# A change to a kernel

A Trainium2 kernel in raw Bass. Each change is traced through the code before it is run; then its result is given, and at the end why.

## The inputs

From the reference program:

~~~python
D_MODEL = 1024
BATCH = 1
SEQ = 512
DEPTH = 2
CHUNK = 64
RMS_EPS = 1e-6
SSM_GROUP = 16
SSM_WIDTH = D_MODEL // 4
SSM_GROUPS = SSM_WIDTH // SSM_GROUP
SSM_STATE = 64
GMLP_HEADS = 4
GMLP_HEAD_DIM = 64
GMLP_WIDTH = GMLP_HEADS * GMLP_HEAD_DIM
GMLP_BLOCK = 128
ATT_HEADS = 8
ATT_HEAD_DIM = 64
ATT_WIDTH = ATT_HEADS * ATT_HEAD_DIM
KV_RANK = 128
IDX_HEADS = 4
IDX_DIM = 64
TOPK_MAX = 256
Q_BLOCK = 128
MIX_WIDTH = SSM_WIDTH + GMLP_WIDTH + ATT_WIDTH
IN_SIZES = (SSM_WIDTH, GMLP_WIDTH, GMLP_WIDTH, ATT_WIDTH, KV_RANK, IDX_HEADS * IDX_DIM, IDX_DIM, IDX_HEADS)
IN_WIDTH = sum(IN_SIZES)
IN_SPLITS = [sum(IN_SIZES[:i + 1]) for i in range(len(IN_SIZES) - 1)]
PEER_HEADS = 8
PEER_KEY_DIM = 128
PEER_N_KEYS = 128
PEER_N_EXPERTS = PEER_N_KEYS * PEER_N_KEYS
PEER_TOPK = 16
PEER_TOKEN_BLOCK = 128
kernel_name = "hybrid_s5_gmlp_dsa_peer_adaln"
~~~

The reference program's inputs, by name, type and shape:

~~~text
x: float32 [1, 512, 1024]
c: float32 [1, 1024]
norm1_g: float32 [2, 1024]
norm2_g: float32 [2, 1024]
w_mod: float32 [2, 1024, 6144]
b_mod: float32 [2, 6144]
w_in: float32 [2, 1024, 1732]
ssm_a_re_log: float32 [2, 16, 64]
ssm_a_im: float32 [2, 16, 64]
ssm_b_re: float32 [2, 16, 64, 16]
ssm_b_im: float32 [2, 16, 64, 16]
ssm_c_re: float32 [2, 16, 16, 64]
ssm_c_im: float32 [2, 16, 16, 64]
ssm_d: float32 [2, 256]
ssm_log_dt: float32 [2, 16]
ssm_w_glu: float32 [2, 256, 256]
ssm_b_glu: float32 [2, 256]
gmlp_w_sp: float32 [2, 4, 128, 128]
gmlp_b_sp: float32 [2, 4, 128]
kv_norm_g: float32 [2, 128]
w_uk: float32 [2, 8, 64, 128]
w_uv: float32 [2, 8, 128, 64]
w_out: float32 [2, 1024, 1024]
peer_w_q: float32 [2, 1024, 1024]
peer_k1: float32 [2, 128, 64]
peer_k2: float32 [2, 128, 64]
peer_u: float32 [2, 16384, 1024]
peer_v: float32 [2, 16384, 1024]
final_g: float32 [1024]
~~~

## The kernel

This version passes the check below. Parts that the changes do not touch are left out, as marked.

~~~python
import math
from contextlib import ExitStack
import numpy as np
import concourse.bass as bass
from concourse import mybir
F32 = mybir.dt.float32
I32 = mybir.dt.int32
U32 = mybir.dt.uint32
ALU = mybir.AluOpType
ACT = mybir.ActivationFunctionType
AXX = mybir.AxisListType.X
D = 1024
T = 128
SEQ = 512
NB = SEQ // T
DEPTH = 2
KT = D // 128
EPS = 1e-6
IN_W = 1732
# ... lines 20 to 25 left out
PAR_W, RAW_W = 2820, 288
NC = 4 * 16 + 12 * 4
NR = 8
NSTEP = T // 4
HS, HE = NSTEP // 2, HK // 2
NWM = 4
WML = 31 + 33 * 16
MOD_EARLY = 4
# ... lines 34 to 37 left out
C_V, C_Q, C_CKV, C_QI, C_KI, C_WI = 512, 768, 1280, 1408, 1664, 1728
GROUPS = [(0, 512), (512, 512), (1024, 512), (1536, IN_W - 1536)]
SHIFT1, SCALE1, GATE1, SHIFT2, SCALE2, GATE2 = range(6)
# ... lines 41 to 58 stand in the diff
    n = (DOTS_FIRST if is_first(b) else DOTS)[stage]
    return n if i is None else n[i]
def mix_by(b, stage, i=None):
    n = (MIX_FIRST if is_first(b) else MIX)[stage]
    return n if i is None else n[i]
NAMES = """x_in idx_moved bsp_in ss1 h_ready hT_ps hT_sb proj_ps proj_sb ki_cached bu_ps bu_used prods y_ps glu_in glu_th
yg_ready z_ps z_th vn_ready ckvn_ready g_ps mix_ready ckvT_ps ckv_cached sc_ps relu_sb qa_ps qa_sb
# ... lines 66 to 72 stand in the diff
        def sb(name, cols, dt=F32, rows=128):
            return ctx.enter_context(nc.sbuf_tensor(name, [rows, cols], dt))
        def ps(name, cols):
            return ctx.enter_context(nc.psum_tensor(name, [128, cols], F32))
        ringU = [sb(f"ringU{i}", D) for i in range(NR)]
        ringV = [sb(f"ringV{i}", D) for i in range(NR)]
        wm = [sb(f"wm{i}", WML) for i in range(2)]
        wring = [sb(f"wring{i}", KT * 512) for i in range(2)]
        modb = sb("modb", 6 * D)
        wk = sb("wk", 4 * D)
        xs, hh, hT = sb("xs", D), sb("hh", D), sb("hT", D)
        mixT = sb("mixT", D)
        pr = sb("pr", 3 * 512 + 260)
        h2g, g2g = sb("h2g", D), sb("g2g", D)
        cosT, sinT = sb("cosT", D), sb("sinT", D)
        BBre, BBim = sb("BBre", 256), sb("BBim", 256)
        nCre, crep = sb("nCre", 256), sb("crep", KT * 32)
# ... lines 90 to 97 left out
        sums = sb("sums", 128)
        ones = sums[0:1, :]
# ... lines 100 to 108 left out
        raw, c_in = wk[:, 0:RAW_W], wk[:, 280:288]
        iota16 = sb("iota16", 16)
        cols = sb("cols", 64)
        it = sb("it", 16, I32)
        state = sb("state", 16)
        py = ps("py", D)
# ... lines 115 to 120 stand in the diff
        def col(i, n=1):
            return cols[:, i:i + n]
        SS1, RS1, SS2, RS2, B128, LIMP, PCOL, HALF = range(8)
        V5, R5, MU, DEN, NM, RD, WSC, CACT = 9, 14, 19, 23, 31, 39, 47, 55
        S = {n: ctx.enter_context(nc.semaphore(n)) for n in NAMES}
        nums = sorted(s.num for s in S.values())
# ... lines 127 to 137 left out
        def legs(eng, leg):
            for n in range(2 * NB + 2):
                l, b = divmod(n, NB)
                mixers = n < 2 * NB
                leg(min(l, 1), b if mixers else None, mixers, LANDU * (n - 1) if 1 <= n <= 2 * NB else None,
                    divmod(n - 2, NB) if n >= 2 else None, n)
        def tiles(n):
            return (HE if n == 1 else 0), LANDV * (n - 1) - LANDV // 2
        def parameter_loads(eng, l):
            eng.dma_start(par[:, :], A["par"][l]).then_inc(S["par_in"], 16)
            eng.dma_start(hh[:, :], A["norm1_g"][l].partition_broadcast(128),
# ... lines 149 to 151 left out
        def _(pool):
            pool.memset(ident[:, :], 0.0).then_inc(consts, 1)
            pool.memset(sums[:, :], 0.0).then_inc(consts, 1)
# ... lines 155 to 165 left out
            for p in range(0, 128, 32):
                pool.wait_ge(consts, 11 + p // 32)
                pool.memset(sums[p:p + 1, :], 1.0).then_inc(consts, 1)
# ... lines 169 to 216 left out
        def _(a):
            a.wait_ge(consts, 19)
            def leg(l, b, mixers, u, v_, g):
# ... lines 220 to 238 left out
                def squashed(half):
                    a.wait_ge(S["act_pre"], half + 1)
                    a.activation(wts[:, half * HE:(half + 1) * HE], wts[:, half * HE:(half + 1) * HE], ACT.Tanh,
                                 scale=GELU_S).then_inc(S["act_th"], 1)
                def turned(half, src):
                    a.wait_ge(S["wT_ps"], half + 1)
                    a.activation(wT[half][:, :], src, ACT.Copy).then_inc(S["wT_sb"], 1)
                    a.wait_ge(S["wT_sb"], half + 1)
                    if half == 0:
                        most[0] = NSTEP // NWM
                def copy(dst, src, sem):
                    a.activation(dst, src, ACT.Copy).then_inc(S[sem], 1)
                def modulation(n0, n1):
                    for m in range(n0, n1, 2):
                        for n in (m, m + 1):
                            a.wait_ge(S["part_ps"], 4 * (n + 1))
                            copy(hT[:, (n % 2) * 512:(n % 2 + 1) * 512], pw[:, (n % 2) * 512:(n % 2 + 1) * 512], "part_sb")
                        for n in (m, m + 1):
# ... lines 257 to 265 stand in the diff
                    a.wait_ge(S["x_in"], 16)
                    a.activation(pr[:, 512:1536], xs[:, :], ACT.Square, accum_out=col(SS1)).then_inc(S["ss1"], 1)
                    columns(mix_by(b, "start"))
                    for n in range(2):
                        a.wait_ge(S["hT_ps"], n + 1)
                        copy(hT[:, n * 512:(n + 1) * 512], pj[n][:, :], "hT_sb")
                    for n in range(4):
                        a.wait_ge(S["proj_ps"], n + 1)
                        wide = 512 if n < 3 else 260
                        copy(pr[:, n * 512:n * 512 + wide], pj[n % 2][:, 0:wide], "proj_sb")
# ... lines 276 to 283 stand in the diff
                    columns(mix_by(b, "states"))
# ... lines 285 to 291 stand in the diff
                    columns(mix_by(b, "gated"))
                    a.wait_ge(S["z_ps"], 1)
# ... lines 294 to 300 stand in the diff
                        a.wait_ge(S["sc_ps"], h + 1)
                        a.activation(wk[:, 2048 + h * 512:2048 + h * 512 + W], pw[:, h * 512:h * 512 + W],
                                     ACT.Relu).then_inc(S["relu_sb"], 1)
                    for n in range(2):
                        a.wait_ge(S["qa_ps"], n + 1)
                        for i in range(4):
                            a.activation(hh[:, n * 512 + i * 128:n * 512 + (i + 1) * 128], pj[n][:, i * 128:(i + 1) * 128], ACT.Copy,
                                         scale=AHD ** -0.5 / SLOPES[2 * i + n]).then_inc(S["qa_sb"], 1)
                    columns(mix_by(b, "picked"))
                    def evac_p(h):
# ... lines 311 to 313 left out
                        copy(hT[:, (h % 2) * 512:(h % 2) * 512 + W], pj[h % 2][:, 0:W], "pt_sb")
                        if h in (3, 7):
# ... lines 316 to 318 left out
                            copy(pr[:, (h // 4) * 512:(h // 4 + 1) * 512], pw[:, 1024:1536], "o_sb")
                    for h in range(AH):
# ... lines 321 to 328 left out
                        if u is not None and h == turnover(b) + 2:
                            turned(0, pw[:, 1536:1664])
                        columns(mix_by(b, "heads", h))
# ... lines 332 to 335 left out
                    copy(mixT[:, 512:1024], pw[:, 1536:2048], "yc_sb")
                    columns(mix_by(b, "values"))
                    a.wait_ge(S["x1_ready"], 2)
# ... lines 339 to 344 stand in the diff
                    columns(mix_by(b, "queries", 0))
                    for n in range(2):
                        a.wait_ge(S["pq_ps"], n + 1)
                        copy(pr[:, n * 512:(n + 1) * 512], pj[n][:, :], "pq_sb")
                        if n == 0:
# ... lines 350 to 357 stand in the diff
                    if u is not None:
                        squashed(0)
                        turned(0, pw[:, 1536:1664])
                if u is not None:
# ... lines 362 to 364 left out
                    turned(1, pj[1][:, 0:128])
# ... lines 366 to 368 left out
        def _(t):
            t.wait_ge(consts, 15)
            def leg(l, b, mixers, u, v_, g):
# ... lines 372 to 374 left out
                def mix(n):
                    if v_ is None and u is None:
                        return
                    while done[0] < min(n, NSTEP if u is not None else HS):
# ... lines 379 to 386 left out
                        for c in range(2):
                            for j in range(4):
                                at = 31 + 33 * (NWM * j + i) - m % HS
                                mm = t.matmul(py[32 * j:32 * j + 32, c * 512:(c + 1) * 512], wm[e % 2][:, at:at + 32],
                                              ringV[(4 * m + j) % NR][:, c * 512:(c + 1) * 512],
                                              start=m == HS, stop=m == HS - 1)
                                if c == 1:
                                    mm.then_inc(S["mixed"], 1)
                        done[0] += 1
                def weights_turned(dst, half):
                    t.wait_ge(S["w_ready"], half + 1)
                    for lo in (0, 64):
                        mm = t.matmul(dst[lo:lo + 64, :], wts[:, half * HE:(half + 1) * HE], ident[:, :], start=True, stop=True)
                    mm.then_inc(S["wT_ps"], 1)
                def turn(dst, src, last=None):
                    m = t.transpose(dst, src, ident[:, :])
                    if last:
                        m.then_inc(S[last], 1)
                wn = [0]
# ... lines 406 to 412 stand in the diff
                    return wring[n % 2]
                def modulation(m):
                    for n in (m, m + 1):
                        wt = weights()
                        if n >= 2:
                            t.wait_ge(S["part_sb"], n - 1)
                        at = (n % 2) * 512
                        for k in range(KT):
                            j = k % 4
                            mm = t.matmul(pw[32 * j:32 * j + 32, at:at + 512], crep[:, k * 32:(k + 1) * 32],
                                          wt[:, k * 512:(k + 1) * 512], start=k < 4, stop=k >= 4)
                            if k >= 4:
                                mm.then_inc(S["part_ps"], 1)
                    for n in (m, m + 1):
                        t.wait_ge(S["part_sb"], n + 1)
                        if n >= 2:
                            t.wait_ge(S["mod_sb"], n - 1)
                        at = 1024 + (n % 2) * 512
                        t.matmul(pw[:, at:at + 512], sums[:, :], hT[:, (n % 2) * 512:(n % 2 + 1) * 512], start=True, stop=False)
# ... lines 432 to 441 stand in the diff
                            modulation(m)
                    mix(mix_by(b, "start"))
                    t.wait_ge(S["h_ready"], 1)
                    for k in range(KT):
                        turn(pj[k // 4][:, (k % 4) * 128:(k % 4 + 1) * 128], hh[:, k * 128:(k + 1) * 128],
                             "hT_ps" if k % 4 == 3 else None)
                    t.wait_ge(S["hT_sb"], 2)
                    def across(dst, wt, gc, c0, width, last=None):
                        for k in range(KT):
                            mm = t.matmul(dst, wt[:, k * gc + c0:k * gc + c0 + width], hT[:, k * 128:(k + 1) * 128],
                                          start=k == 0, stop=k == KT - 1)
                        return mm
                    def along(dst, wt, gc, c0, width):
                        for k in range(KT):
                            mm = t.matmul(dst, hT[:, k * 128:(k + 1) * 128], wt[:, k * gc + c0:k * gc + c0 + width],
                                          start=k == 0, stop=k == KT - 1)
                        return mm
                    wt = weights()
                    for f in range(4):
                        mm = across(pj[0][:, f * 128:(f + 1) * 128], wt, 512, f * 128, 128)
                    mm.then_inc(S["proj_ps"], 1)
                    mix(mix_by(b, "projected", 0))
                    wt = weights()
                    along(pj[1][:, 0:256], wt, 512, 0, 256)
                    for f in range(2):
                        mm = across(pj[1][:, 256 + f * 128:384 + f * 128], wt, 512, 256 + f * 128, 128)
                    mm.then_inc(S["proj_ps"], 1)
                    def injected():
                        t.wait_ge(S["proj_sb"], 1)
                        for ri, BB in enumerate((BBre, BBim)):
                            for j in range(2):
                                for q in range(4):
                                    mm = t.matmul(pw[:, q * 512 + ri * 256 + j * 128:q * 512 + ri * 256 + (j + 1) * 128],
                                                  BB[32 * q:32 * q + 32, j * 128:(j + 1) * 128],
                                                  pr[32 * q:32 * q + 32, j * 128:(j + 1) * 128], start=True, stop=True)
                        mm.then_inc(S["bu_ps"], 1)
                    if not is_first(b):
# ... lines 479 to 481 left out
                    mix(mix_by(b, "projected", 1))
                    wt = weights()
                    for f in range(2):
                        across(pj[0][:, f * 128:(f + 1) * 128], wt, 512, f * 128, 128)
                    along(pj[0][:, 256:384], wt, 512, 256, 128)
                    across(pj[0][:, 384:512], wt, 512, 384, 128).then_inc(S["proj_ps"], 1)
                    mix(mix_by(b, "projected", 2))
                    wt = weights()
                    gc = GROUPS[3][1]
                    t.wait_ge(S["proj_sb"], 2)
                    across(pj[1][:, 0:128], wt, gc, 0, 128)
                    across(pj[1][0:64, 128:256], wt, gc, 128, 64)
                    across(pj[1][64:128, 128:256], wt, gc, 128, 64)
                    along(pj[1][:, 256:260], wt, gc, 192, 4).then_inc(S["proj_ps"], 1)
# ... lines 496 to 502 stand in the diff
                        t.wait_ge(S["bb_in"], 2)
# ... lines 504 to 510 stand in the diff
                        for q in range(4):
                            m = q * 2 + j
                            dst = pj[0][32 * q:32 * q + 32, j * 128:(j + 1) * 128]
                            cs = slice(j * 128 + 32 * q, j * 128 + 32 * q + 32)
# ... lines 515 to 521 stand in the diff
                    t.wait_ge(S["bsp_in"], 16)
                    t.wait_ge(S["ki_cached"], 1)
                    for h in range(4):
                        dst = pj[1][64 * (h % 2):64 * (h % 2) + 64, (h // 2) * 128:(h // 2 + 1) * 128]
                        t.matmul(dst, wk[:, 1024 + h * 64:1088 + h * 64], wsT[:, h * 128:(h + 1) * 128], start=True, stop=False)
                        mm = t.matmul(dst, ones[0:1, 0:64], bsp[0:1, h * 128:(h + 1) * 128], start=False, stop=True)
                    mm.then_inc(S["g_ps"], 1)
# ... lines 529 to 535 stand in the diff
                    for jo in range(2):
                        for ji in range(2):
                            mm = t.matmul(pj[0][:, 256 + jo * 128:384 + jo * 128],
# ... lines 539 to 545 stand in the diff
                    W = seen(b)
                    for h in range(IH if b > 0 else 0):
                        lo = 64 * (h % 2)
                        at = 1408 if h < 2 else 1536
                        t.matmul(pw[:, h * 512:h * 512 + W], pr[lo:lo + 64, at:at + 128], kiT_all[lo:lo + 64, 0:W],
# ... lines 551 to 553 left out
                    for n in range(2):
                        for i in range(4):
                            at = 768 + i * 128 if i < 2 else 1024 + (i - 2) * 128
                            mm = t.matmul(pj[n][:, i * 128:(i + 1) * 128], wuk[64 * n:64 * n + 64, i * 128:(i + 1) * 128],
                                          pr[64 * n:64 * n + 64, at:at + 128], start=True, stop=True)
                        mm.then_inc(S["qa_ps"], 1)
                    mix(mix_by(b, "picked"))
# ... lines 561 to 563 left out
                    def logits(h):
# ... lines 565 to 567 left out
                        t.matmul(pw[:, (h % 2) * 512:(h % 2) * 512 + W], q, ckvT_all[:, 0:W],
                                 start=True, stop=True).then_inc(S["lg_ps"], 1)
                    def values(h):
# ... lines 571 to 579 left out
                        for s in range(b + 1):
                            mm = t.matmul(pw[:, 1024 + (h % 4) * 128:1152 + (h % 4) * 128], ckv_all[:, s * 128:(s + 1) * 128],
                                          hT[:, (h % 2) * 512 + s * 128:(h % 2) * 512 + (s + 1) * 128], start=s == 0, stop=s == b)
                        mm.then_inc(S["o_ps"], 1)
                    logits(0)
                    for h in range(AH):
                        if h + 1 < AH:
                            logits(h + 1)
                        if h >= 1:
                            values(h - 1)
                        if u is not None and h == turnover(b) + 2:
                            weights_turned(pw[:, 1536:1664], 0)
                        mix(mix_by(b, "heads", h))
                    values(AH - 1)
# ... lines 594 to 596 left out
                    for h in range(AH):
                        mm = t.matmul(pw[64 * (h % 2):64 * (h % 2) + 64, 1536 + (h // 2) * 128:1664 + (h // 2) * 128],
                                      wuv[:, h * 64:(h + 1) * 64], pr[:, h * 128:(h + 1) * 128], start=True, stop=True)
                    mm.then_inc(S["yc_ps"], 1)
                    mix(mix_by(b, "values"))
                    t.wait_ge(S["yc_sb"], 1)
                    for n in range(2):
                        wt = weights()
                        for k in range(KT):
                            mm = t.matmul(pj[n][:, :], mixT[:, k * 128:(k + 1) * 128], wt[:, k * 512:(k + 1) * 512],
# ... lines 607 to 612 stand in the diff
                             "h2T_ps" if k % 4 == 3 else None)
                    mix(mix_by(b, "h2"))
                    t.wait_ge(S["h2T_sb"], 2)
                    for n in range(2):
                        wt = weights()
                        for f in range(4):
                            mm = across(pj[n][:, f * 128:(f + 1) * 128], wt, 512, f * 128, 128)
                        mm.then_inc(S["pq_ps"], 1)
                        mix(mix_by(b, "queries", n))
                    t.wait_ge(S["pq_sb"], 2)
                    for half in range(2):
                        for f in range(PH):
                            mm = t.matmul(pw[:, (half * 8 + f) * 128:(half * 8 + f + 1) * 128], pr[64 * half:64 * half + 64, f * 128:(f + 1) * 128],
# ... lines 626 to 631 stand in the diff
                        weights_turned(pw[:, 1536:1664], 0)
                mix(NSTEP)
                if mixers:
                    t.wait_ge(S["routed"], 1)
                    for half in range(2):
                        for lo in (0, 64):
                            t.matmul(pj[0][lo:lo + 64, half * 128:(half + 1) * 128], hT[:, 512 + half * HE:512 + (half + 1) * HE],
                                     ident[:, :], start=True, stop=True)
                if u is not None:
                    weights_turned(pj[1][:, 0:128], 1)
# ... lines 642 to 644 left out
        def _(v):
# ... lines 646 to 652 left out
            def leg(l, b, mixers, u, v_, g):
                done, chained = [0], [0]
                def link(ins):
                    chained[0] += 1
                    ins.then_inc(S["chain"], 1)
                    v.wait_ge(S["chain"], chained[0])
# ... lines 659 to 673 left out
                def activate(half):
                    hs = slice(half * HE, (half + 1) * HE)
                    v.wait_ge(S["dots"], (half + 1) * HE)
# ... lines 677 to 679 left out
                def weigh(half):
                    hs = slice(half * HE, (half + 1) * HE)
                    v.wait_ge(S["act_th"], half + 1)
# ... lines 683 to 685 left out
                def finished():
# ... lines 687 to 689 left out
                    if v_[0] < DEPTH - 1:
                        v.tensor_tensor(xn, xn, py[:, :], ALU.add).then_inc(S["xn_ready"], 1)
# ... lines 692 to 698 left out
                def final_gain():
                    if v_ is not None and v_[0] == DEPTH - 1:
                        v.wait_ge(S["gain_in"], 16)
                        v.scalar_tensor_tensor(xn, xn, col(RS1), wk[:, 2 * D:3 * D], ALU.mult, ALU.mult).then_inc(S["xo_ready"], 1)
                        v.wait_ge(S["xo_ready"], 1)
                def rsqrt(dst, src, bits):
                    tmp = bits.bitcast(F32)
                    link(v.tensor_scalar(bits, src.bitcast(I32), 1, None, ALU.logical_shift_right))
                    link(v.tensor_scalar(dst.bitcast(I32), bits, -1.0, float(0x5f3759df), ALU.mult, ALU.add))
                    for _ in range(3):
                        link(v.scalar_tensor_tensor(tmp, dst, -0.5, dst, ALU.mult, ALU.mult))
                        link(v.tensor_tensor(tmp, tmp, src, ALU.mult))
                        link(v.scalar_tensor_tensor(dst, tmp, 1.5, dst, ALU.add, ALU.mult))
                def sm8(i):
                    return sm[:, i * 8:(i + 1) * 8]
                def exp8(dst, x, lo, hi):
# ... lines 715 to 724 left out
                        link(v.tensor_scalar(p, p, c, None, ALU.add))
                    link(v.tensor_scalar(n, n, 127.0, None, ALU.add))
                    link(v.tensor_copy(q.bitcast(I32), n))
# ... lines 728 to 740 stand in the diff
                    dt, lre, mag = sm8(3), sm8(4), sm8(5)
                    exp8(dt, ldt, -87.0, 88.0)
                    exp8(lre, are, -87.0, 88.0)
# ... lines 744 to 746 left out
                    gathered(dots_by(b, "prepared", 2))
# ... lines 748 to 786 left out
                def parameters(mag, lre, aim, cr, ci, t1, t2):
# ... lines 788 to 845 left out
                    gathered(dots_by(b, "prepared", 9))
# ... lines 847 to 856 left out
                    v.tensor_copy(BBre[:, :], pw[:, 0:256]).then_inc(S["bb_in"], 1)
                    v.tensor_copy(BBim[:, :], pw[:, 256:512]).then_inc(S["bb_in"], 1)
                def gained(i, gain, count):
                    v.scalar_tensor_tensor(mod(i), mod(i), 1.0, gain, ALU.add, ALU.mult).then_inc(S["gained"], 1)
                    v.wait_ge(S["gained"], count)
                def mod(i, c0=0, n=D):
                    return modb[:, i * D + c0:i * D + c0 + n]
                def normed(ss, rs, scale, shift, ready):
                    link(v.tensor_scalar(col(ss), col(ss), 1.0 / D, EPS, ALU.mult, ALU.add))
                    rsqrt(col(rs), col(ss), it[:, 2:3])
                    link(v.scalar_tensor_tensor(hh[:, :], xs[:, :], col(rs), mod(scale), ALU.mult, ALU.mult))
# ... lines 868 to 875 stand in the diff
                        link(v.tensor_scalar(col(B128), col(B128), 128.0, None, ALU.add))
                        link(v.tensor_scalar(col(LIMP), col(LIMP), 128.0, None, ALU.add))
                    gathered(dots_by(b, "start"))
# ... lines 879 to 885 stand in the diff
                    bre, bim = pq[:, :, 0, :], pq[:, :, 1, :]
                    def q4(x):
                        return x.rearrange("p (q x) -> p q x", q=4)
                    t1, t2, t3, t4 = (wk[:, i * D:(i + 1) * D] for i in range(4))
# ... lines 890 to 898 left out
                    gathered(dots_by(b, "projected", 2))
                    for m in range(8):
                        ms = slice(m * 128, (m + 1) * 128)
                        mg = m8[:, m:m + 1].broadcast_to([128, 128])
# ... lines 903 to 905 left out
                    gathered(dots_by(b, "projected", 3))
# ... lines 907 to 913 left out
                    v.tensor_tensor(state[:, 0:8], last(t1), last(t3), ALU.subtract).then_inc(S["state_re"], 1)
# ... lines 915 to 937 left out
                    v.tensor_tensor(mixT[:, 256:512], pj[1][:, 0:256], pr[:, 256:512], ALU.mult).then_inc(S["mix_ready"], 1)
# ... lines 939 to 961 left out
                    if b == 0:
                        link(v.tensor_tensor(D_, am, nd, ALU.add))
                        gathered(dots_by(b, "picked", TOPK // 8 - 1))
                    else:
# ... lines 966 to 973 left out
                        gathered(dots_by(b, "scored"))
                        for r in range(TOPK // 8):
                            link(v.max(top8[:, :], sc))
                            link(v.match_replace(sc, top8[:, :], sc, GONE))
                            gathered(dots_by(b, "picked", r))
# ... lines 979 to 985 stand in the diff
                        v.wait_ge(S["exp_done"], h + 1)
                        link(v.reciprocal(col(RD + h), col(DEN + h)))
                        P = wk[:, 3072 + (h % 2) * 512:3072 + (h % 2) * 512 + W]
                        v.tensor_scalar(P, P, col(RD + h), None, ALU.mult).then_inc(S["p_ready"], 1)
                    for h in range(AH):
# ... lines 991 to 994 left out
                        v.tensor_tensor_reduce(out=L, in0=D_, in1=pw[:, (h % 2) * 512:(h % 2) * 512 + W], scale=-SLOPES[h],
# ... lines 996 to 1003 left out
                        gathered(dots_by(b, "heads", h))
# ... lines 1005 to 1007 left out
                    gathered(dots_by(b, "values"))
                    final_gain()
                    for n in range(2):
                        v.wait_ge(S["out_ps"], n + 1)
                        ns = slice(n * 512, (n + 1) * 512)
# ... lines 1013 to 1070 left out
                    v.tensor_tensor(gw8, cv8, cv8[:, :, 0:1].broadcast_to([128, 8, 16]), ALU.subtract).then_inc(S["top_ready"], 1)
# ... lines 1072 to 1085 left out
                    if v_ is not None:
                        v.wait_ge(S["x_out"], 16)
# ... lines 1088 to 1103 left out
                    v.tensor_tensor(gw8, gw8, cols[:, V5:V5 + 8].unsqueeze(2).broadcast_to([128, 8, 16]), ALU.mult).then_inc(S["routed"], 1)
# ... lines 1105 to 1128 left out
                if mixers:
# ... lines 1130 to 1132 left out
                    if b == 1:
                        note(v.tensor_copy(g2g[:, :], mod(GATE2)))
                meet(v, "dve")
            legs(v, leg)
        @block.sync
        def _(sp):
            sp.wait_ge(consts, 19)
# ... lines 1140 to 1151 stand in the diff
                    if n >= 2:
                        sem, count = users[n - 2]
                        sp.wait_ge(S[sem], count)
                    sp.dma_start(wring[n % 2][:, 0:KT * width].rearrange("p (k c) -> p k c", k=KT),
                                 src.rearrange("(k p) c -> p k c", p=128)[:, :, c0:c0 + width]).then_inc(S[f"w_l{n % 2}"], 16)
                def passed():
# ... lines 1158 to 1161 left out
                    if mixers:
                        sp.wait_ge(S["nmax"], 1)
                    sp.dma_start(wk[:, D:2 * D], x_mix[rows, :]).then_inc(S["x1_loaded"], 16)
                    if gl == DEPTH - 1:
                        if mixers:
                            sp.wait_ge(S["exp_done"], AH)
                        sp.dma_start(wk[:, 2 * D:3 * D], bcast(A["final_g"])).then_inc(S["gain_in"], 16)
                        sp.wait_ge(S["xo_ready"], 1)
                        sp.dma_start(out.rearrange("o s d -> (o s) d")[rows, :], wk[:, D:2 * D]).then_inc(S["x_out"], 16)
                    else:
                        sp.wait_ge(S["xn_ready"], 1)
                        sp.dma_start(x_mid[rows, :], wk[:, D:2 * D]).then_inc(S["x_out"], 16)
# ... lines 1174 to 1201 stand in the diff
                    sp.wait_ge(S["x_out"], 16)
# ... lines 1203 to 1209 stand in the diff
                for s in go.values():
                    sp.sem_inc(s, 1)
            legs(sp, leg)
_INS = ["x", "norm1_g", "norm2_g", "w_mod", "b_mod", "w_in", "gmlp_b_sp", "w_out", "peer_w_q", "peer_u", "peer_v", "final_g"]
# ... lines 1214 to 1241 left out
def kernel(**inputs):
# ... lines 1243 to 1245 left out
    arrays, A = {}, {}
    host = {name: np.ascontiguousarray(inputs[name]) for name in _INS}
    host.update(laid_out(inputs))
    for name, a in host.items():
        arrays[f"in_{name}"] = a
        A[name] = nc.dram_tensor(f"in_{name}", a.shape, mybir.dt.from_np(a.dtype), kind="ExternalInput").ap()
# ... lines 1252 to 1255 left out
~~~

## The check

Each version is built for the chip and then run in the instruction-level simulator with its race detector on. The run must end, and the outputs must be finite and agree with the reference within bounds. A version can fail by a data race, a semaphore race, a deadlock, NaN or inf, wrong values, a read of memory that it has not written, or a refusal by the build. The simulator fills memory that was never written with NaN and refuses most reads of bytes that still belong to an earlier tile.

## Change 1, to the kernel above

~~~diff
--- before.py
+++ after.py
@@ -41,18 +41,20 @@
 DOTS = {"start": 5, "projected": [0, 14, 18, 21], "states": 30, "gated": 34, "scored": 38,
         "picked": [38 + (r + 1) * 10 // 16 for r in range(16)], "heads": [48 + (h + 1) * 26 // 8 for h in range(8)],
         "values": 82, "x1": 83, "queries": 95, "routing": [101, 107, 113, 117, 120, 122, 124]}
-DOTS_FIRST = {"prepared": [1, 2, 5, 9, 12, 16, 20, 24, 28, 31], "start": 14, "projected": [0, 36, 40, 44],
-              "states": 52, "gated": 56, "scored": 58, "picked": [60] * 16,
-              "heads": [60 + (h + 1) * 24 // 8 for h in range(8)], "values": 90, "x1": 91, "queries": 103,
-              "routing": [108, 113, 117, 120, 122, 124, 126]}
+DOTS_FIRST = {"prepared": [3, 4, 7, 10, 13, 16, 19, 22, 25, 28], "start": 2, "projected": [0, 30, 34, 38],
+              "states": 44, "gated": 48, "scored": 54, "picked": [56] * 16,
+              "heads": [56 + (h + 1) * 26 // 8 for h in range(8)], "values": 88, "x1": 89, "queries": 101,
+              "routing": [106, 111, 116, 119, 121, 123, 125]}
 MIX = {"start": 1, "projected": [2, 3, 4, 5], "states": 6, "gated": 7, "picked": 11,
        "heads": [12, 13, 14, 15, 16, 16, 16, 18], "values": 19, "x1": 20, "h2": 21, "queries": [22, 23], "routing": 28}
-MIX_FIRST = dict(MIX, mod=[0, 1, 1, 2, 9, 10, 11, 11, 12, 13, 14, 14], start=3, projected=[4, 6, 7, 8], states=10, gated=12,
-                 picked=15, heads=[15, 16, 16, 16, 18, 19, 19, 20], values=21, x1=22, h2=23, queries=[24, 25], routing=29)
+MIX_FIRST = dict(MIX, mod=[0] * 12, start=1, projected=[2, 4, 5, 7], states=10, gated=12,
+                 picked=14, heads=[14, 15, 16, 16, 16, 17, 18, 19], values=20, x1=21, h2=22, queries=[23, 24], routing=28)
 def is_first(b):
     return b == 0
 def turnover(b):
-    return 1 if is_first(b) else 4
+    return 2 if is_first(b) else 4
+def is_fresh(l, b):
+    return l == 0 and b == 0
 def seen(b):
     return (b + 1) * T
 def dots_by(b, stage, i=None):
@@ -66,7 +68,7 @@
 lg_ps nmax exp_done p_ready pt_ps pt_sb o_ps o_sb yc_ps yc_sb out_ps x1_ready ss2 h2_ready
 h2T_ps h2T_sb pq_ps pq_sb s_ps top_ready gexp routed chain act_pre act_th w_ready wT_ps wT_sb wm_ready dots
 mixed xn_ready x1_loaded x1_saved cc_exp crep_ready e_ready e_ps mod_ps mod_sb gained b_loaded params par_in gain1_in gain2_in part_ps part_sb bb_in w_l0 w_l1
-gain_in state_re xo_ready x_out""".split()
+gain_in state_re xo_ready x_out late_ps late_sb nmod_ps nmod_sb nmod_out late_b mod_in mod_in2""".split()
 def build(nc, A, out):
     ctx = ExitStack()
     with ctx:
@@ -115,6 +117,7 @@
         pj = [ps("pj0", 512), ps("pj1", 512)]
         pw = ps("pw", 4 * 512)
         x_mid = nc.dram_tensor("x_mid", [SEQ, D], F32, kind="Internal").ap()
+        mod_next = nc.dram_tensor("mod_next", [128, 6 * D], F32, kind="Internal").ap()
         x_mix = nc.dram_tensor("x_mix", [SEQ, D], F32, kind="Internal").ap()
         ux = A["peer_u"].rearrange("l e d -> (l e) d")
         vx = A["peer_v"].rearrange("l e d -> (l e) d")
@@ -257,9 +260,21 @@
                             a.wait_ge(S["mod_ps"], n + 1)
                             copy(modb[:, n * 512:(n + 1) * 512], pw[:, 1024 + (n % 2) * 512:1536 + (n % 2) * 512], "mod_sb")
                             columns(mix_by(b, "mod", n))
+                def later(m):
+                    for n in (m, m + 1):
+                        half = slice((n % 2) * 512, (n % 2 + 1) * 512)
+                        a.wait_ge(S["late_ps"], 4 * (n + 1))
+                        copy(ringV[6][:, half], py[:, half], "late_sb")
+                    for n in (m, m + 1):
+                        half = slice((n % 2) * 512, (n % 2 + 1) * 512)
+                        a.wait_ge(S["nmod_ps"], n + 1)
+                        if n >= 2:
+                            a.wait_ge(S["nmod_out"], 16 * (n - 1))
+                        copy(ringV[7][:, half], pw[:, half] if m == 0 else pj[n % 2][:, :], "nmod_sb")
                 if mixers:
                     if is_first(b):
                         parameter_loads(a, l)
+                    if is_fresh(l, b):
                         a.wait_ge(S["params"], 16)
                         a.activation(cols[:, CACT:CACT + 8], c_in, ACT.Exp, scale=-1.0).then_inc(S["cc_exp"], 1)
                         modulation(0, MOD_EARLY)
@@ -276,8 +291,9 @@
                         if n < 3:
                             columns(mix_by(b, "projected", n))
                     copy(kiT_all[:, bass.ds(b * T, T)], pj[1][:, 128:256], "ki_cached")
+                    if is_fresh(l, b):
+                        modulation(4, 8)
                     if is_first(b):
-                        modulation(4, 8)
                         a.wait_ge(S["y_ps"], 1)
                         a.dma_start(wk[:, 3 * D:4 * D], A["norm2_g"][l].partition_broadcast(128),
                                     allow_slow_non_contiguous=True).then_inc(S["gain2_in"], 16)
@@ -285,7 +301,7 @@
                     a.wait_ge(S["ckvT_ps"], 1)
                     copy(ckvT_all[:, bass.ds(b * T, T)], pj[1][:, 256:384], "ckv_cached")
                     copy(ckv_all[:, bass.ds(b * T, T)], wk[:, 1664:1792], "ckv_cached")
-                    if is_first(b):
+                    if is_fresh(l, b):
                         modulation(8, 10)
                     a.wait_ge(S["glu_in"], 1)
                     a.activation(wk[:, 256:512], wk[:, 256:512], ACT.Tanh, scale=GELU_S).then_inc(S["glu_th"], 1)
@@ -294,7 +310,7 @@
                     for j in range(2):
                         a.activation(wk[:, 512 + j * 128:640 + j * 128], pj[0][:, 256 + j * 128:384 + j * 128], ACT.Tanh,
                                      scale=0.5, bias=bgh[:, j:j + 1]).then_inc(S["z_th"], 1)
-                    if is_first(b):
+                    if is_fresh(l, b):
                         modulation(10, 12)
                     W = seen(b)
                     for h in range(IH if b > 0 else 0):
@@ -339,6 +355,8 @@
                     columns(mix_by(b, "x1"))
                     a.activation(hT[:, :], xs[:, :], ACT.Square, accum_out=col(SS2)).then_inc(S["ss2"], 1)
                     columns(mix_by(b, "h2"))
+                    if is_fresh(l, b):
+                        later(0)
                     for n in range(2):
                         a.wait_ge(S["h2T_ps"], n + 1)
                         copy(hT[:, n * 512:(n + 1) * 512], pj[n][:, :], "h2T_sb")
@@ -350,8 +368,15 @@
                             columns(mix_by(b, "queries", 1))
                     for _ in range(2):
                         columns(mix_by(b, "routing"))
+                    if is_fresh(l, b):
+                        later(2)
+                        later(4)
+                        later(6)
                     a.wait_ge(S["top_ready"], 1)
                     a.activation(gate_w[:, :], gate_w[:, :], ACT.Exp).then_inc(S["gexp"], 1)
+                    if is_fresh(l, b):
+                        later(8)
+                        later(10)
                 if not mixers:
                     while mixed[0] < HS:
                         columns(min(HS, mixed[0] + NWM))
@@ -406,7 +431,7 @@
                 def weights():
                     n = wn[0]
                     wn[0] += 1
-                    if is_first(b):
+                    if is_fresh(l, b):
                         t.wait_ge(S[f"w_l{n % 2}"], 16 * (n // 2 + 1))
                     elif n >= 2:
                         t.wait_ge(S[f"w_l{n % 2}"], 16 * (n // 2))
@@ -432,10 +457,30 @@
                         t.matmul(pw[:, at:at + 512], ones[0:1, :], modb[0:1, n * 512:(n + 1) * 512],
                                  start=False, stop=True).then_inc(S["mod_ps"], 1)
                         mix(mix_by(b, "mod", n))
+                def later(m):
+                    for n in (m, m + 1):
+                        wt = weights()
+                        half = slice((n % 2) * 512, (n % 2 + 1) * 512)
+                        if n >= 2:
+                            t.wait_ge(S["late_sb"], n - 1)
+                        for k in range(KT):
+                            j = k % 4
+                            mm = t.matmul(py[32 * j:32 * j + 32, half], crep[:, k * 32:(k + 1) * 32],
+                                          wt[:, k * 512:(k + 1) * 512], start=k < 4, stop=k >= 4)
+                            if k >= 4:
+                                mm.then_inc(S["late_ps"], 1)
+                    for n in (m, m + 1):
+                        half = slice((n % 2) * 512, (n % 2 + 1) * 512)
+                        t.wait_ge(S["late_sb"], n + 1)
+                        if n >= 2:
+                            t.wait_ge(S["nmod_sb"], n - 1)
+                        dst = pw[:, half] if m == 0 else pj[n % 2][:, :]
+                        t.matmul(dst, sums[:, :], ringV[6][:, half], start=True, stop=False)
+                        t.matmul(dst, ones[0:1, :], ringV[n // 2][0:1, half], start=False, stop=True).then_inc(S["nmod_ps"], 1)
                 if u is not None:
                     t.wait_ge(S["idx_moved"], 4)
                 if mixers:
-                    if is_first(b):
+                    if is_fresh(l, b):
                         t.wait_ge(S["crep_ready"], 1)
                         t.wait_ge(S["b_loaded"], 16)
                         for m in range(0, MOD_EARLY, 2):
@@ -496,7 +541,8 @@
                     mix(mix_by(b, "projected", 3))
                     if is_first(b):
                         t.wait_ge(S["e_ready"], 1)
-                        t.wait_ge(S["mod_sb"], MOD_EARLY)
+                        if is_fresh(l, b):
+                            t.wait_ge(S["mod_sb"], MOD_EARLY)
                         for i in range(2):
                             turn(pw[:, i * 128:(i + 1) * 128], wk[:, 512 + i * 128:640 + i * 128])
                             turn(pw[:, 256 + i * 128:384 + i * 128], wk[:, 768 + i * 128:896 + i * 128], "e_ps" if i else None)
@@ -504,7 +550,8 @@
                         injected()
                         t.wait_ge(S["bu_used"], 1)
                         t.wait_ge(S["proj_sb"], 4)
-                        modulation(4)
+                        if is_fresh(l, b):
+                            modulation(4)
                     t.wait_ge(S["prods"], 1)
                     t.wait_ge(S["proj_sb"], 3)
                     for j in range(2):
@@ -515,7 +562,7 @@
                             for i, (C, at) in enumerate(((CCre, 0), (nCre, 2048), (nCim, 1024), (nCim, 3072))):
                                 mm = t.matmul(dst, C[:, cs], wk[:, at + m * 128:at + (m + 1) * 128], start=i == 0, stop=i == 3)
                     mm.then_inc(S["y_ps"], 1)
-                    if is_first(b):
+                    if is_fresh(l, b):
                         modulation(6)
                     mix(mix_by(b, "states"))
                     t.wait_ge(S["vn_ready"], 1)
@@ -529,7 +576,7 @@
                     t.wait_ge(S["ckvn_ready"], 1)
                     t.wait_ge(S["mix_ready"], 1)
                     turn(pj[1][:, 256:384], wk[:, 1664:1792], "ckvT_ps")
-                    if is_first(b):
+                    if is_fresh(l, b):
                         modulation(8)
                     mix(mix_by(b, "gated"))
                     t.wait_ge(S["yg_ready"], 1)
@@ -539,7 +586,7 @@
                                           wglu[:, ji * 256 + jo * 128:ji * 256 + (jo + 1) * 128],
                                           wk[:, ji * 128:(ji + 1) * 128], start=ji == 0, stop=ji == 1)
                     mm.then_inc(S["z_ps"], 1)
-                    if is_first(b):
+                    if is_fresh(l, b):
                         modulation(10)
                         t.wait_ge(S["mod_sb"], 12)
                     t.wait_ge(S["bu_used"], 1)
@@ -607,6 +654,9 @@
                                           start=k == 0, stop=k == KT - 1)
                         mm.then_inc(S["out_ps"], 1)
                     mix(mix_by(b, "x1"))
+                    if is_fresh(l, b):
+                        t.wait_ge(S["late_b"], 96)
+                        later(0)
                     t.wait_ge(S["h2_ready"], 1)
                     for k in range(KT):
                         turn(pj[k // 4][:, (k % 4) * 128:(k % 4 + 1) * 128], hh[:, k * 128:(k + 1) * 128],
@@ -626,6 +676,9 @@
                                           kT[64 * half:64 * half + 64, :], start=True, stop=True)
                     mm.then_inc(S["s_ps"], 1)
                     mix(mix_by(b, "routing"))
+                    if is_fresh(l, b):
+                        for m in range(2, 12, 2):
+                            later(m)
                 if not mixers:
                     mix(HS)
                     if u is not None:
@@ -728,13 +781,15 @@
                     link(v.tensor_scalar(q.bitcast(I32), q.bitcast(I32), 23, None, ALU.logical_shift_left))
                     link(v.tensor_tensor(dst, p, q, ALU.mult))
                 def discretised():
-                    v.wait_ge(S["cc_exp"], 1)
-                    e = cols[:, CACT:CACT + 8]
-                    link(v.tensor_scalar(e, e, 1.0, None, ALU.add))
-                    link(v.reciprocal(e, e))
-                    link(v.tensor_tensor(e, e, c_in, ALU.mult))
-                    v.tensor_copy(crep[:, :].rearrange("p (k m) -> p k m", k=KT),
-                                  e.unsqueeze(2).broadcast_to([128, KT, 32])).then_inc(S["crep_ready"], 1)
+                    v.wait_ge(S["params"], 16)
+                    if l == 0:
+                        v.wait_ge(S["cc_exp"], 1)
+                        e = cols[:, CACT:CACT + 8]
+                        link(v.tensor_scalar(e, e, 1.0, None, ALU.add))
+                        link(v.reciprocal(e, e))
+                        link(v.tensor_tensor(e, e, c_in, ALU.mult))
+                        v.tensor_copy(crep[:, :].rearrange("p (k m) -> p k m", k=KT),
+                                      e.unsqueeze(2).broadcast_to([128, KT, 32])).then_inc(S["crep_ready"], 1)
                     gathered(dots_by(b, "prepared", 0))
                     gathered(dots_by(b, "prepared", 1))
                     are, aim, ldt = (raw[:, 256 + 8 * i:264 + 8 * i] for i in range(3))
@@ -868,8 +923,11 @@
                     v.tensor_tensor(hh[:, :], hh[:, :], mod(shift), ALU.add).then_inc(S[ready], 1)
                 def mixer():
                     if is_first(b):
-                        found = discretised()
-                        v.wait_ge(S["mod_sb"], MOD_EARLY)
+                        if l == 0:
+                            found = discretised()
+                            v.wait_ge(S["mod_sb"], MOD_EARLY)
+                        else:
+                            v.wait_ge(S["mod_in"], 16)
                         v.wait_ge(S["gain1_in"], 16)
                         gained(SCALE1, hh[:, :], 1)
                     else:
@@ -879,7 +937,7 @@
                     v.wait_ge(S["ss1"], 1)
                     normed(SS1, RS1, SCALE1, SHIFT1, "h_ready")
                     if is_first(b):
-                        parameters(*found)
+                        parameters(*(found if l == 0 else discretised()))
                     gathered(dots_by(b, "projected", 1))
                     v.wait_ge(S["bu_ps"], 1)
                     pq = pw[:, :].rearrange("p (q r x) -> p q r x", q=4, r=2)
@@ -979,7 +1037,10 @@
                         link(v.tensor_scalar(D_, sc, -2e38, NEG, ALU.is_gt, ALU.mult))
                         link(v.tensor_tensor(D_, D_, nd, ALU.add))
                     if is_first(b):
-                        v.wait_ge(S["mod_sb"], 10)
+                        if l == 0:
+                            v.wait_ge(S["mod_sb"], 10)
+                        else:
+                            v.wait_ge(S["mod_in2"], 16)
                         v.wait_ge(S["gain2_in"], 16)
                         gained(SCALE2, wk[:, 3 * D:4 * D], 2)
                     def scale_p(h):
@@ -1140,12 +1201,18 @@
             def bcast(row, n=128):
                 return row.partition_broadcast(n)
             def leg(l, b, mixers, u, v_, g):
-                wn = [0 if is_first(b) else 2]
+                fresh = is_fresh(l, b)
+                wn = [0 if fresh else 2]
                 users = [("proj_ps", i + 1) for i in range(4)]
-                if is_first(b):
+                if fresh:
                     users = ([("part_ps", 4 * (i + 1)) for i in range(MOD_EARLY)] + users
                              + [("part_ps", 4 * (i + 1)) for i in range(MOD_EARLY, 12)])
-                users += [("out_ps", 1), ("out_ps", 2), ("pq_ps", 1), ("pq_ps", 2)]
+                users += [("out_ps", 1), ("out_ps", 2)]
+                if fresh:
+                    users += [("late_ps", 4), ("late_ps", 8)]
+                users += [("pq_ps", 1), ("pq_ps", 2)]
+                if fresh:
+                    users += [("late_ps", 4 * (i + 1)) for i in range(2, 12)]
                 def weights(src, c0, width):
                     n = wn[0]
                     wn[0] += 1
@@ -1174,28 +1241,51 @@
                 if mixers:
                     if is_first(b):
                         sp.dma_start(raw, A["raw"][l]).then_inc(S["params"], 16)
+                    if fresh:
                         sp.dma_start(modb[0:1, :], A["b_mod"][l].rearrange("(o n) -> o n", o=1)).then_inc(S["b_loaded"], 16)
                     src = A["x"].rearrange("o s d -> (o s) d") if l == 0 else x_mid
                     sp.dma_start(xs[:, :], src[bass.ds(b * T, T), :]).then_inc(S["x_in"], 16)
-                    if is_first(b):
+                    if is_first(b) and l > 0:
+                        sp.dma_start(modb[:, 0:2 * D], mod_next[:, 0:2 * D]).then_inc(S["mod_in"], 16)
+                        sp.dma_start(modb[:, 2 * D:6 * D], mod_next[:, 2 * D:6 * D]).then_inc(S["mod_in2"], 16)
+                    if fresh:
                         for n in range(MOD_EARLY):
                             weights(A["w_mod"][l], n * 512, 512)
-                    for c0, width in GROUPS if is_first(b) else GROUPS[2:]:
+                    for c0, width in GROUPS if fresh else GROUPS[2:]:
                         weights(A["w_in"][l], c0, width)
                         if c0 == GROUPS[2][0]:
                             sp.dma_start(bsp[0:1, :], A["gmlp_b_sp"][l].rearrange("(o h) t -> o (h t)", o=1)).then_inc(S["bsp_in"], 16)
-                    if is_first(b):
+                    if fresh:
                         for n in range(MOD_EARLY, 12):
                             weights(A["w_mod"][l], n * 512, 512)
+                        for i in range(6):
+                            sp.dma_start(ringV[i][0:1, :], A["b_mod"][1].rearrange("(o n) -> o n", o=1)
+                                         [:, i * D:(i + 1) * D]).then_inc(S["late_b"], 16)
                     for c0 in (0, 512):
                         weights(A["w_out"][l], c0, 512)
                     passed()
+                    def kept(n):
+                        sp.wait_ge(S["nmod_sb"], n + 1)
+                        sp.dma_start(mod_next[:, n * 512:(n + 1) * 512],
+                                     ringV[7][:, (n % 2) * 512:(n % 2 + 1) * 512]).then_inc(S["nmod_out"], 16)
+                    if fresh:
+                        for n in range(2):
+                            weights(A["w_mod"][1], n * 512, 512)
                     for c0 in (0, 512):
                         weights(A["peer_w_q"][l], c0, 512)
                     sp.wait_ge(S["x1_ready"], 2)
                     sp.dma_start(x_mix[bass.ds(b * T, T), :], xs[:, :]).then_inc(S["x1_saved"], 16)
-                    for c0, width in GROUPS[:2]:
-                        weights(A["w_in"][l], c0, width)
+                    if fresh:
+                        for n in range(2, 12):
+                            weights(A["w_mod"][1], n * 512, 512)
+                            if n >= 3:
+                                kept(n - 3)
+                        for n in range(9, 12):
+                            kept(n)
+                        sp.wait_ge(S["nmod_out"], 16 * 12)
+                    if g + 1 < 2 * NB:
+                        for c0, width in GROUPS[:2]:
+                            weights(A["w_in"][(g + 1) // NB], c0, width)
                 if not mixers:
                     passed()
                 if v_ is not None:
@@ -1203,7 +1293,7 @@
                 if mixers:
                     sp.wait_ge(S["x1_saved"], 16)
                     for i in range(2):
-                        sp.wait_ge(S[f"w_l{i}"], 16 * ((wn[0] - (0 if is_first(b) else 2)) // 2))
+                        sp.wait_ge(S[f"w_l{i}"], 16 * ((wn[0] - (0 if fresh else 2)) // 2))
                 sp.wait_ge(arrive, 4)
                 sp.sem_inc(arrive, -4)
                 sp.sem_clear(range(nums[0], nums[-1] + 1))
~~~

### Trace

1. The diff, hunk by hunk.
- The tables `DOTS_FIRST` and `MIX_FIRST` are re-paced, `turnover` for a first block goes from 1 to 2, and `is_fresh` is added.
- Eight semaphores are added, and DRAM `mod_next` [128, 6144].
- ACT: `modulation` runs only when fresh. The new `later(m)` copies `py` to `ringV[6]`, then `pw` or `pj` to `ringV[7]`.
- PE: `weights()` waits change; the new `later` writes `py`, then `pw` banks 0 and 1 (m = 0) or `pj` (m ≥ 2), raising `late_ps` and `nmod_ps`.
- DVE: `discretised` does the `crep` work for l = 0 only; for l = 1 it runs after `normed`. `mod_in` and `mod_in2` replace `mod_sb`.
- SP: the `users` list, the loads of `b_mod[1]` and `w_mod[1]`, `kept(n)`, the reload of `modb`, and the prefetch for leg g+1.

2. Does the weight ring count agree? In the fresh leg the loads are 0–3 `w_mod`, 4–7 `w_in`, 8–15 `w_mod`, 16–17 `w_out`, 18–19 `w_mod[1]`, 20–21 `peer_w_q`, 22–31 `w_mod[1]`, 32–33 the prefetch.
`users` is `part_ps` ×4, `proj_ps` ×4, `part_ps` ×8, `out_ps` ×2, `late_ps` 4 and 8, `pq_ps` ×2, `late_ps` 12..48, which makes 32 entries. Load 18 waits `out_ps` 1, load 20 waits `late_ps` 4, load 33 waits `late_ps` 48. PE consumes in that order. The final wait is 16·(34//2) = 272 per slot, and 17 loads per slot give 272.
Leg 4 is not fresh: wn starts at 2 and its groups 0 and 1 were prefetched in leg 3 from `w_in[(3+1)//4]`. Leg 7 skips the prefetch; wn ends at 8, so the wait is 48 for three loads per slot. Both agree.

3. Can `later` deadlock? PE runs `later(0)` after the `out_ps` matmuls and before the h2 transposes; ACT runs it before its `h2T_ps` waits. PE runs `later(2..10)` straight after `s_ps`. ACT runs 2, 4, 6, then waits `top_ready`, then runs 8 and 10.
`top_ready` comes from DVE after the scores and needs nothing of `later(2)` to `later(10)`. PE at n = 8 waits `late_sb` 7, which ACT gave in `later(6)`. SP's `kept(0)` follows load 23 and waits `nmod_sb` 1, given in `later(0)`. ACT at n = 2 waits `nmod_out` 16, from `kept(0)`, which needs only load 23 (`pq_ps` 2). At n = 11 ACT needs `nmod_out` 160, that is `kept(9)`, which needs `nmod_sb` 10. No cycle shows.

4. Are the operands legal and written? `py[32j:32j+32, half]` is one bank and column tile j, the form `modulation` uses. `ringV[6]` is filled on 128 partitions before `sums` multiplies it. The bias row `ringV[n // 2][0:1, half]` is rows 0–5, covered by `late_b` 96 = 6·16, a wait for the full total. `ringV` and `py` have no gather user in leg 0, where u and v_ are None. Nothing unwritten is read.

5. Is `ringV[6]` safe on reuse? The ACT copy for n = 2 waits `late_ps` 12. PE issued those matmuls after the nmod matmuls of n = 0 and 1, and the Trainium skill's TensorE page states that matmuls start and complete in program order. The `py` write for n waits `late_sb` n−1, so copies 0..n−2 are done. Closed.

6. Is `ringV[7]` safe on reuse? ACT for n ≥ 2 has `a.wait_ge(S["nmod_out"], 16 * (n - 1))` and then overwrites half n % 2, which the DMA of `kept(n-2)` reads. Every `kept` uses the one semaphore: `.then_inc(S["nmod_out"], 16)`.
For n = 2 the wait is 16 and is meant for `kept(0)`. Can `kept(1)` be in flight then? SP order is load 23, `kept(0)`, load 24, `kept(1)`. Load 24 waits `users[22]` = `late_ps` 12, raised by PE's n = 2 partial products. `kept(1)` waits `nmod_sb` 2, already given by `later(0)`. Neither needs ACT's `nmod_out` wait nor completion of DMA 0.
So two DMAs that nothing orders may both raise `nmod_out` while ACT waits for 16. The Trainium skill's DMA page says completion is not FIFO per issuing engine, and warns that with two DMAs in flight on one semaphore a wait for the earlier can be met by the later's partial increments; it asks for one semaphore per in-flight slot.
The timing does not remove this: DMA 0 is issued right behind two 2 MiB loads, and `late_ps` 12 needs only the first of them. It recurs at n = 3: the wait is 32, and `kept(2)` needs `nmod_sb` 3, given before that wait, plus load 25. The weight ring, by contrast, has `w_l0` and `w_l1`, with each reload held back by a consumer. This is a finding.

7. Is `pj` safe after `later(10)`? PE at n = 11 waits `nmod_sb` 10, meaning copies 0–9. ACT's copy of n = 10 out of `pj[0]` is the eleventh increment. PE then does `mix(NSTEP)`, empty in leg 0, waits `routed` 1 and writes `pj[0][lo:lo + 64, ...]`.
Does `routed` imply that copy? The printed ACT feed into routing is `gexp`, issued before `later(8)` and `later(10)`, and no changed DVE line waits on `nmod_sb`. So PE's write and ACT's read of `pj[0]` look unordered: a second finding, a data race met at the end of the leg. Timing probably keeps them apart, since the n = 11 matmuls fill the gap, but no wait orders them.

8. `pw` in `later(0)`: PE has waited `yc_sb`, which follows the heads' logits, and the later score matmuls wait `pq_sb` 2, which ACT gives after its `pw` copies. That closes.

9. Leg 4: `mod_in` covers SHIFT1 and SCALE1, `mod_in2` covers columns 2D–6D before SCALE2, and `mod_next` was drained by `nmod_out` 192 in leg 0. The scratch of the moved `discretised` is in lines left out. Pacing: dots at heads[2] is 56 + 9 = 65, above 64 if HE is 64; heads[4] = 16 = HS, with the turn at h = 4 placed before `heads[5]` = 17. These agree.

10. Weighing: values and counts look right. Two ordering faults remain. The shared `nmod_out` is met first, at ACT's wait for n = 2, and it is a partial wait over DMAs that nothing orders. The `pj[0]` overwrite comes later in the same leg. The forecast is a semaphore race, with the data race next if same-queue DMAs are taken as ordered.

Verdict before the run: it fails with a semaphore race (chance of passing: 7 in 100).

### Result

The version failed with a semaphore race.

~~~text
SemaphoreRace: Activation (I-8414) waits for semaphore $188 nmod_out >= 16, which can be met by SP (I-23596) (incremented it to 16) and also by SP (I-23600) (incremented it to 32): on hardware the wait may pass after either.
~~~

## Trying a fix

Step 6 found this: the Activation wait for `nmod_out` >= 16 is n = 2's, and SP's two increments are `kept(0)` and `kept(1)`. Each half of `ringV[7]` needs its own semaphore. Step 7's missing wait before `pj[0]` is reused is mended too.

~~~diff
--- before.py
+++ after.py
@@ -69,5 +69,5 @@
 h2T_ps h2T_sb pq_ps pq_sb s_ps top_ready gexp routed chain act_pre act_th w_ready wT_ps wT_sb wm_ready dots
 mixed xn_ready x1_loaded x1_saved cc_exp crep_ready e_ready e_ps mod_ps mod_sb gained b_loaded params par_in gain1_in gain2_in part_ps part_sb bb_in w_l0 w_l1
-gain_in state_re xo_ready x_out late_ps late_sb nmod_ps nmod_sb nmod_out late_b mod_in mod_in2""".split()
+gain_in state_re xo_ready x_out late_ps late_sb nmod_ps nmod_sb nmod_out0 nmod_out1 late_b mod_in mod_in2""".split()
 def build(nc, A, out):
     ctx = ExitStack()
@@ -270,5 +270,5 @@
                         a.wait_ge(S["nmod_ps"], n + 1)
                         if n >= 2:
-                            a.wait_ge(S["nmod_out"], 16 * (n - 1))
+                            a.wait_ge(S[f"nmod_out{n % 2}"], 16 * (n // 2))
                         copy(ringV[7][:, half], pw[:, half] if m == 0 else pj[n % 2][:, :], "nmod_sb")
                 if mixers:
@@ -680,4 +680,5 @@
                         for m in range(2, 12, 2):
                             later(m)
+                        t.wait_ge(S["nmod_sb"], 12)
                 if not mixers:
                     mix(HS)
@@ -1268,5 +1269,5 @@
                         sp.wait_ge(S["nmod_sb"], n + 1)
                         sp.dma_start(mod_next[:, n * 512:(n + 1) * 512],
-                                     ringV[7][:, (n % 2) * 512:(n % 2 + 1) * 512]).then_inc(S["nmod_out"], 16)
+                                     ringV[7][:, (n % 2) * 512:(n % 2 + 1) * 512]).then_inc(S[f"nmod_out{n % 2}"], 16)
                     if fresh:
                         for n in range(2):
@@ -1283,5 +1284,6 @@
                         for n in range(9, 12):
                             kept(n)
-                        sp.wait_ge(S["nmod_out"], 16 * 12)
+                        for i in range(2):
+                            sp.wait_ge(S[f"nmod_out{i}"], 16 * 6)
                     if g + 1 < 2 * NB:
                         for c0, width in GROUPS[:2]:
~~~

On one slot, `kept(n)` waits for the ACT copy that itself waited for `kept(n - 2)`, so no later DMA can fill the count; six DMAs per slot make the final 96. PE's wait for `nmod_sb` 12 needs only matmuls already issued and `kept(9)`, so no cycle arises. The risk is a hidden fault in leg 4, where the moved `discretised` uses scratch from left-out lines. A pass is more likely than not. Chance of passing: 71 in 100.

The patched version passed the check.

The run shows no further fault in the tested legs, leg 4 included; the patched version was not run on a chip. It cures the race: stores of the two halves may still overlap. "needs only matmuls already issued and `kept(9)`" is too narrow: ACT also waits for `top_ready` and the earlier stores. Waiting for `nmod_sb` 11 would free `pj[0]`; 12 orders PE after one more copy than that overwrite needs. That hunk was not tested alone. "needs its own semaphore" is too strict: with the one semaphore, SP could instead wait for `nmod_out` >= `16 * n` before it issues the DMA of `kept(n)` (not run).

## Why change 1 failed

The Trainium skill's DMA page gives the deciding rule: two DMAs in flight on one semaphore can fill a count meant for the earlier one. With two DMAs in flight on one semaphore, the increment outside the count is safe only if it is ordered after the wait or after the increments counted; here neither held.

Before the change there were no such stores: `modulation` copied straight into `modb`. A chip could be harmed (not run): ACT may overwrite half 0 of `ringV[7]` before all DMA engines have read it, spoiling `mod_next`.

The trace in hindsight. The forecast was right, and step 6 decided it. The recounts hold: 32 `users` entries, 34 loads, 272 per slot, and 160 for n = 11.

Step 7's second fault, the unordered `pj[0]` overwrite, was not reached by the failing run, and no run tested it alone. The patched version rules it out: `t.wait_ge(S["nmod_sb"], 12)` holds PE until ACT's last `pj` copies are done. Step 7's "Timing probably keeps them apart" was a guess, and its `routed` path partly runs through left-out lines. Step 4's claim about gather users and step 9's pacing with HE = 64 also rest on left-out lines. The failing result did not settle the steps after the race; the pass of the patched version shows no fault there, without proving each argument.

To carry over. When a two-slot buffer is drained by DMAs, check whether the next slot's DMA, on the same semaphore, can be issued both before the wait on the earlier one has passed and before the earlier one has completed. If so, order it after either of these, or give each slot its own completion semaphore and show that the slot's next DMA is ordered so.
